# A change to a kernel

A Trainium2 kernel in raw Bass. Each change is traced through the code before it is run; then its result is given, and at the end why.

## The inputs

From the reference program:

~~~python
D_MODEL = 1024
BATCH = 1
SEQ = 128
DEPTH = 2
DEC_BATCH = 1
DEC_SEQ = 256
PAST_LEN = 128
GRID_W = 64
GDN_HEADS = 4
GDN_DK = 128
GDN_DV = 128
GDN_W = GDN_HEADS * GDN_DV
SHORT_CONV = 5
GDN_CHUNK = 64
GLA_HEADS = 4
GLA_DK = 64
GLA_DV = 128
GLA_KW = GLA_HEADS * GLA_DK
GLA_VW = GLA_HEADS * GLA_DV
GLA_RANK = 16
GLA_TAU = 16.0
GLA_CHUNK = 64
DIFF_HEADS = 4
DIFF_DH = 64
DIFF_VD = 2 * DIFF_DH
DIFF_QW = DIFF_HEADS * 2 * DIFF_DH
DIFF_VW = DIFF_HEADS * DIFF_VD
Q_BLOCK = 128
ROPE_THETA = 10000.0
MIX_W = 512
N_BRANCH = 3
N_EXPERTS = 16
N_GROUPS = 4
GROUP_SIZE = N_EXPERTS // N_GROUPS
TOP_K = 2
D_FF = 512
ALPHA = (2 * DEPTH) ** 0.25
BETA_INIT = (8 * DEPTH) ** -0.25
EPS = 1e-6
IN_SIZES = (3 * GDN_W, GDN_W, 2 * GDN_HEADS, 2 * GDN_HEADS,
            GLA_KW, GLA_KW, GLA_VW, GLA_VW, 2 * GLA_RANK,
            DIFF_QW, DIFF_QW, DIFF_VW, N_BRANCH * D_MODEL)
IN_SPLITS = tuple(sum(IN_SIZES[:i + 1]) for i in range(len(IN_SIZES) - 1))
D_IN = sum(IN_SIZES)
~~~

The reference program's inputs, by name, type and shape:

~~~text
x_prompt: float32 [1, 128, 1024]
x_sample: float32 [1, 256, 1024]
c: float32 [1, 1024]
state_gdn: float32 [1, 2, 2, 4, 128, 128]
state_gla: float32 [1, 2, 2, 4, 64, 128]
cache_k: float32 [1, 2, 128, 4, 128]
cache_v: float32 [1, 2, 128, 4, 128]
c_ctx: float32 [1024]
w_mod: float32 [2, 1024, 6144]
b_mod: float32 [2, 6144]
w_in: float32 [2, 1024, 8240]
gdn_conv: float32 [2, 5, 1536]
gdn_a_log: float32 [2, 2, 4]
gdn_dt_bias: float32 [2, 2, 4]
gdn_norm: float32 [2, 128]
gla_w_gate: float32 [2, 2, 16, 256]
gla_b_gate: float32 [2, 2, 256]
gla_norm: float32 [2, 128]
diff_lambda: float32 [2, 4, 64]
diff_norm: float32 [2, 128]
w_branch: float32 [2, 3, 512, 1024]
w_out: float32 [2, 1024, 1024]
ln_g: float32 [2, 2, 1024]
ln_b: float32 [2, 2, 1024]
router_w: float32 [1024, 16]
router_b: float32 [16]
exp_w_gate: float32 [2, 16, 1024, 512]
exp_w_up: float32 [2, 16, 1024, 512]
exp_w_down: float32 [2, 16, 512, 1024]
~~~

## The kernel

This version passes the check below. Parts that the changes do not touch are left out, as marked.

~~~python
from contextlib import ExitStack
import concourse.bass as bass
import numpy as np
from concourse import mybir
F32 = mybir.dt.float32
U32 = mybir.dt.uint32
ALU = mybir.AluOpType
ACT = mybir.ActivationFunctionType
AX = mybir.AxisListType
P = 128
D = 1024
KC = D // P
DEPTH = 2
SEQ, DEC = 128, 256
T = (SEQ + DEC) // P
TOK = T * P
H = 4
W5 = 512
GLA_DK = 64
HALF = 64
RANK = 16
DH = 64
PAST = 128
KEYS = DEC + PAST
TAPS = 5
E = 16
NG = 4
ALPHA = (2 * DEPTH) ** 0.25
EPS = 1e-6
TAU = 16.0
DIR = 2
LEVELS = 7
CW = TOK + 2
COL = (0, SEQ + 2, SEQ + 2 + P)
IN_COL = dict(qkv=0, z=1536, ba=2048, gqk=2064, gv=2576, r=3088, lr=3600, dq=3632, dk=4144, dv=4656, merge=5168)
RING = 3
SLOTS = 64
MORE = TOK * 2 // SLOTS
JOBS = E + MORE + 2
PAIRS_MAX = (E + MORE) // 2
EP = E + 1
CHUNK_W = KC * W5
PAIRS = ((0, 0), (1, 2), (2, 1))
def lam_init(l):
    return 0.8 - 0.6 * float(np.exp(-0.3 * l))
# ... lines 46 to 71 left out
    for half, where in enumerate((pos // 64, pos % 64)):
# ... lines 73 to 81 left out
def program(nc, a, consts, y_prompt, y_sample, new_gdn, new_gla, new_k, new_v):
    order, place, dense_end = [], {}, []
    _, cwhere = constants()
    with ExitStack() as ctx:
        def sb(name, width, parts=P):
            return ctx.enter_context(nc.sbuf_tensor(name, [parts, width], F32))
        sems = {}
        def sem(name):
            if name not in sems:
                sems[name] = ctx.enter_context(nc.semaphore(name))
            return sems[name]
# ... lines 93 to 119 left out
        lnp, mtmp = tail[:, 0:2 * D], tail[:, 2 * D:]
# ... lines 121 to 124 left out
        banks = [ctx.enter_context(nc.psum_tensor(f"bank{b}", [P, W5], F32)) for b in range(8)]
# ... lines 126 to 128 left out
        def c(name, a0=None, a1=None):
            at, w = cwhere[name]
            return cst[:, at + (a0 or 0):at + (w if a1 is None else a1)]
        def fan(ap, n):
            return ap.unsqueeze(1).broadcast_to([ap.shape[0], n, ap.shape[-1]])
        def wide(ap, w):
            return ap.unsqueeze(2).broadcast_to([ap.shape[0], ap.shape[1], w])
        xv = x[:, :].rearrange("p (t d) -> p t d", t=T)
        xtv = xt[:, :].rearrange("p (k t) -> p k t", k=KC)
        gatev = gate[:, :].rearrange("p (c d) -> p c d", c=2)
# ... lines 139 to 147 left out
        yacc = proj[:, T * D:].rearrange("p (t d) -> p t d", t=T)
# ... lines 149 to 164 left out
        jobs = ctx.enter_context(nc.sbuf_tensor("jobs", [1, 3 * JOBS + 1 + DEPTH], mybir.dt.int32))
        def col(at, n):
            return small[:, at:at + n]
        BETA, GG, GC, TOTC, EGC, ETOT, ETAIL, BEGC = (24 * n for n in range(8))
        AB, EXPA, LAM, LPROD, SS, RS, NM, SUMP, RP, ST, MV, RTR, GSEL, NMR = 192, 216, 224, 228, 360, 376, 392, 396, 400, 228, 428, 440, 1062, 1068
# ... lines 170 to 173 left out
        def take(pe, key):
            b = turn[0] % 7
            turn[0] += 1
            if filled[b]:
                pe.wait_ge(bank_free[b], filled[b])
            filled[b] += 1
            fills[key] = (b, filled[b], 0)
            return banks[b], bank_full[b]
        def full(eng, key, e=None):
            b, n, turn_ = fills[key]
            eng.wait_ge(bank_full[b], n if e is None else e * turn_ + n)
            return banks[b], bank_free[b]
        def drained(eng, key, e=None, back=0):
            b, n, turn_ = fills[key]
            eng.wait_ge(bank_free[b], n - back * turn_ if e is None else e * turn_ + (n - back * turn_))
        def arrived(eng, key, e=None):
            if key not in place:
                place[key] = len(order)
                order.append(key)
            n = place[key]
            first = 16 * (n // RING + 1)
            eng.wait_ge(slot_in[n % RING], first if e is None else e * 32 + first)
            return n % RING
        GD = dict(dt=0, a=1, lt=2, m=3, x=4, xt=5, y=6)
        def gd(d, name, h=None):
            at = (d * len(GD) + GD[name]) * W5
            return u_gdn[:, at:at + W5] if h is None else u_gdn[:, at + h * P:at + (h + 1) * P]
        def square(m):
            return u_gdn[:, m % 2 * 388:m % 2 * 388 + CW]
        def conv_out(m):
            return u_gdn[:, 776 + m % 2 * 388:776 + m % 2 * 388 + CW]
        def st_out(d):
            return s_gla[:, d * W5:(d + 1) * W5]
        def glog(t, d):
            return u_gla[:, t * W5 + d * 256:t * W5 + (d + 1) * 256]
        GL = dict(q_in=3, k_in=4, q_dec=5, k_tail=6)
        def gl(name):
            return u_gla[:, GL[name] * W5:(GL[name] + 1) * W5]
        gl_qz, gl_k, gl_dec = u_gla[:, 3584:4608], u_gla[:, 4608:5120], u_gla[:, 5120:5632]
        gl_ln = u_gla[:, 5632:6144]
        def gla_at(d):
            return tail[:, d * W5:(d + 1) * W5]
        def gla_state(p, d):
            at = (min(p, 1) * DIR + d) * W5
            return s_gla[:, at:at + W5]
        def gla_gt(p):
            return col(1030 + 8 * p, 8)
        dk_all = u_att[:, 1024:3072].rearrange("p (h k) -> p h k", h=H)
        def dq_z(s, h):
            return u_att[:, s * W5 + h * P:s * W5 + (h + 1) * P]
        def dp(n, s):
            at = 3072 + (n % 2 * 2 + s) * KEYS
            return u_att[:, at:at + KEYS]
        def dw(i):
            return u_att[:, 4608 + i * KEYS:4608 + (i + 1) * KEYS]
        def dwt(i):
            return u_att[:, 5376 + i * KEYS:5376 + (i + 1) * KEYS]
        EXPERT_BANKS = dict(out=(0, 1), gate=(2,), up=(3,), gather=(4, 5), turned=(6,), back=(7, 0, 1, 2, 3, 4),
                            choice=(5,))
        def made(eng, name, n, k=0):
            b = EXPERT_BANKS[name]
            eng.wait_ge(sem(f"expert_{name}_full"), n * len(b) + (k + 1))
            return banks[b[k]], sem(f"expert_{name}_free")
        def used(eng, name, n, k=0):
            ahead = len(EXPERT_BANKS["back"]) if name == "back" else 0
            eng.wait_ge(sem(f"expert_{name}_free"), n * len(EXPERT_BANKS[name]) + (k + 1 + ahead))
        def added(eng, n, k):
            eng.wait_ge(sem("expert_back_free"), n * len(EXPERT_BANKS["back"]) + (k + 1))
        W_AT, X_AT, S_AT, TURNS_AT, BEFORE_AT = 0, JOBS, 2 * JOBS, 3 * JOBS, 3 * JOBS + 1
        def before_layer(eng, l):
            if l == 0:
                return 0
            eng.wait_ge(sem("jobs_listed"), l)
            return eng.value_load(jobs[0:1, BEFORE_AT + l:BEFORE_AT + l + 1], min_val=E // 2, max_val=l * PAIRS_MAX)
        def turns_of(eng, l):
            eng.wait_ge(sem("jobs_listed"), l + 1)
            return eng.value_load(jobs[0:1, TURNS_AT:TURNS_AT + 1], min_val=E // 2 - 1, max_val=PAIRS_MAX - 1)
        def level_count(l, p, d, v):
            return ((l * 3 + p) * LEVELS + v) * DIR + d + 1
        def silu(act, l, m):
            act.wait_ge(sem("conv_done"), l * 12 + m + 1)
            act.activation(qk[:, m, 0:CW], conv_out(m), ACT.Silu).then_inc(sem("silu_done"), 1)
        def gate_in(act, name, l, v):
            for t in range(T):
                ps, free = full(act, (name, l, t))
                act.activation(v[:, t, :], ps[:, :], ACT.Silu).then_inc(free, 1)
        chosen = col(RTR + 480, 48)
        def branch_root(act, l, br):
            act.wait_ge(sem("branch_var"), l * 3 + br + 1)
            act.activation(col(SS, 12), col(SS, 12), ACT.Sqrt).then_inc(sem("branch_std"), 1)
        def branch_ot(act, l, br):
            for h in range(H):
                ps, free = full(act, ("ot", l, br, h))
                act.activation(ot[:, br * 4 + h, :], ps[:, 0:TOK], ACT.Copy).then_inc(free, 1)
        block = ctx.enter_context(nc.Block())
        def batch(l, p, d):
            return (l * 3 + p) * 2 + d
        @block.tensor
        def _(pe):
# ... lines 273 to 279 left out
            def tokens_product(key, l, w_of, width=W5, scale_key=None):
                for t in range(T):
                    ps, ready = take(pe, (key, l, t))
                    for k in range(KC):
                        mm = pe.matmul(ps[:, 0:width], xtv[:, k, t * P:(t + 1) * P], w_of(k),
                                       start=(k == 0), stop=(k == KC - 1))
                    mm.then_inc(ready, 1)
            def transpose_x(l, which):
                for k in range(KC):
                    ps, ready = take(pe, ("xt", l, which, k))
                    for t in range(T):
                        if k == 0:
                            n = (l * 2 + which) * T
                            if n:
                                pe.wait_ge(sem("x_ready"), n - T + t + 1)
                            elif t == 0:
                                pe.wait_ge(sem("x_in"), 32)
# ... lines 297 to 299 left out
            def finish_branch(l, br):
                pe.wait_ge(sem("branch_normed"), l * 3 + br + 1)
                for h in range(H):
                    ps, ready = take(pe, ("ot", l, br, h))
                    for t in range(T):
                        mm = pe.transpose(ps[:, t * P:(t + 1) * P], ov[:, t, h * P:(h + 1) * P], c("ident"))
                    mm.then_inc(ready, 1)
            def mod_rows(l, j):
                slot = arrived(pe, ("mod", l, j))
                ps, ready = take(pe, ("modrow", l, j))
                for k in range(KC):
                    part = k % 4 * 32
                    mm = pe.matmul(ps[part:part + 32, :], scv[:, k, :], ring_in[slot][:, k, :], start=(k < 4), stop=(k >= 4))
                mm.then_inc(ready, 1)
                chunk_end["mod", l, j] = ("modrow", l, j)
            def mod_columns(l, j):
                drained(pe, ("modrow", l, j))
                if j % 6 == 0 and l * 2 + j // 6:
                    pe.wait_ge(sem("mod_out"), l * 2 + j // 6)
                for b in range(4):
                    at = (l * 48 + j * 4 + b) * 2
                    mm = pe.matmul(mod_bank[:, at:at + 2], mrow[:, b * P:(b + 1) * P], c("fold", 0, 2), start=True, stop=True)
                if j % 6 == 5:
                    mm.then_inc(sem("mod_done"), 1)
            def narrow_rows(ps, cleared, w_of):
                if cleared:
                    pe.wait_ge(sem("narrow_cleared"), cleared)
                for k in range(KC):
                    w = w_of(k)
                    part = k % 4 * 32
                    mm = pe.matmul(ps[part:part + w.shape[-1], 0:TOK], w, xtv[:, k, :], start=(k < 4), stop=(k >= 4))
                return mm
            def fold_tokens(key, copied):
                ps, ready = take(pe, key)
                pe.wait_ge(sem("narrow_copied"), copied)
                for t in range(T):
                    mm = pe.matmul(ps[:, t * E:(t + 1) * E], otok[:, t * P:(t + 1) * P], c("fold", 0, E), start=True, stop=True)
                mm.then_inc(ready, 1)
            def gate_rows(l, which):
                pe.wait_ge(sem("mod_out"), l * 2 + which + 1)
                for half in range(2):
                    for cond in range(2):
                        ps, ready = take(pe, ("modg", l, which, half, cond))
                        for b in range(4):
                            i = 16 + 24 * which + half * 4 + b
                            mm = pe.matmul(ps[:, b * P:(b + 1) * P], modv[:, l, i, cond:cond + 1].broadcast_to([P, P]), c("ident"),
                                           start=True, stop=True)
                        mm.then_inc(ready, 1)
# ... lines 348 to 350 left out
            for l in range(DEPTH):
# ... lines 352 to 407 left out
                def heads(ps, lhs, rhs, ready):
                    for h in range(H):
                        mm = pe.matmul(ps[:, h * P:(h + 1) * P], lhs(h), rhs(h), start=True, stop=True)
                    mm.then_inc(ready, 1)
# ... lines 412 to 704 left out
                for b in range(7):
                    pe.wait_ge(bank_free[b], filled[b])
                pe.wait_ge(sem("mod_out"), min(l * 2 + 3, DEPTH * 2))
                before = before_layer(pe, l)
                def chunk(q, j):
                    pe.wait_ge(sem(f"expert_chunk{j % RING}_in"), q * 64 + 32 * (j // RING + 1))
                    slot = (first_slot + j) % RING
                    return ring[:, slot * CHUNK_W:(slot + 1) * CHUNK_W].rearrange("p (u k n) -> p u k n", u=2, k=4)
                def gather(q):
                    pe.wait_ge(sem("hot"), q + (l + 1))
                    for half, b in enumerate(EXPERT_BANKS["gather"]):
                        for k in range(4):
                            for t in range(T):
                                at = (half * 4 + k) * P
                                mm = pe.matmul(banks[b][:, k * P:(k + 1) * P], htok[:, t, at:at + P],
                                               hot[:, t, :, :].rearrange("p u s -> p (u s)"), start=(t == 0), stop=(t == T - 1))
                        mm.then_inc(sem("expert_gather_full"), 1)
                def hidden(q, name, first_chunk):
                    ps = banks[EXPERT_BANKS[name][0]]
                    for part in range(2):
                        w = chunk(q, first_chunk + part)
                        for k in range(4):
                            for u in range(2):
                                at = (part * 4 + k) * P + u * SLOTS
                                mm = pe.matmul(ps[u * SLOTS:(u + 1) * SLOTS, :], xg[:, at:at + SLOTS], w[:, u, k, :],
                                               start=(part == k == 0), stop=(part == 1 and k == 3))
                        mm.then_inc(sem("expert_chunk_used") if part == 0 else sem(f"expert_{name}_full"), 1)
                def turned(q):
                    used(pe, "up", q)
                    ps = banks[EXPERT_BANKS["turned"][0]]
                    for m in range(4):
                        mm = pe.transpose(ps[:, m * P:(m + 1) * P], hact[:, m * P:(m + 1) * P], c("ident"))
                    mm.then_inc(sem("expert_turned_full"), 1)
                def choice(q):
                    pe.wait_ge(sem("hot_gated"), q + 1)
                    ps = banks[EXPERT_BANKS["choice"][0]]
                    for t in range(T):
                        mm = pe.transpose(ps[:, t * P:(t + 1) * P], hotg[:, t, :, :].rearrange("p u s -> p (u s)"), c("ident"))
                    mm.then_inc(sem("expert_choice_full"), 1)
                def output(q):
                    used(pe, "turned", q)
                    for half in range(2):
                        w = chunk(q, 4 + half)
                        for m in range(4):
                            for u in range(2):
                                at = m * P + u * SLOTS
                                mm = pe.matmul(banks[EXPERT_BANKS["out"][half]][u * SLOTS:(u + 1) * SLOTS, :], ht[:, at:at + SLOTS],
                                               w[:, u, m, :], start=(m == 0), stop=(m == 3))
                        mm.then_inc(sem("expert_out_full"), 1)
                def back(q, bank_wait):
                    used(pe, "choice", q)
                    used(pe, "out", q, 1)
                    for k in range(2 * T):
                        bank_wait(k)
                        pe.matmul(banks[EXPERT_BANKS["back"][k]][:, :], hott[:, k // 2 * P:(k // 2 + 1) * P],
                                  oe[:, k % 2 * W5:(k % 2 + 1) * W5], start=True, stop=True)\
                            .then_inc(sem("expert_back_full"), 1)
# ... lines 762 to 770 left out
                with pe.Fori(0, turns) as i:
# ... lines 772 to 783 left out
                    def bank_wait(k):
                        if k == 0:
                            added(pe, n, 0)
                        elif k == 3:
                            used(pe, "gate", n + 1)
                        elif k == 4:
                            used(pe, "up", n + 1)
                        elif k == 5:
                            used(pe, "gather", n + (l + 2), 0)
                    back(n, bank_wait)
                    used(pe, "gather", n + (l + 2), 1)
                    choice(n + 1)
# ... lines 796 to 802 left out
        def _(sp):
# ... lines 804 to 817 left out
            def load(key):
                name, l, j = key
                slot = place[key] % RING
                sp.dma_start((ring_dn if name == "branch" else ring_in)[slot], source[name](l, j)).then_inc(slot_in[slot], 16)
            def load_pair(l, j, experts):
                slot = (dense_end[l] + j) % RING
                for u, e in enumerate(experts):
                    part = j % 2
                    if j < 4:
                        src = rows(a["exp_w_gate" if j < 2 else "exp_w_up"][l, e])[:, part * 4:(part + 1) * 4, :]
                    else:
                        src = rows(a["exp_w_down"][l, e])[:, :, part * W5:(part + 1) * W5]
                    at = slot * CHUNK_W + u * CHUNK_W // 2
                    sp.dma_start(ring[:, at:at + CHUNK_W // 2].rearrange("p (k n) -> p k n", k=4), src)\
                        .then_inc(sem(f"expert_chunk{j % RING}_in"), 16)
            def pair_used(j, q):
                if j == 0:
                    sp.wait_ge(sem("expert_up_full"), q + 1)
                elif j in (1, 2):
                    sp.wait_ge(sem("expert_out_full"), q * 2 + j)
                elif j == 4:
                    sp.wait_ge(sem("expert_gate_full"), q + 1)
                else:
                    sp.wait_ge(sem("expert_chunk_used"), q * 2 + (1 if j == 3 else 2))
            def reusable(n):
                full(sp, chunk_end[order[n]])
            for l in range(DEPTH):
                first = dense_end[l - 1] if l else 0
                for n in range(first, dense_end[l]):
                    if l == 0 and n == RING:
                        sp.dma_start(cst[:, P + 32:], consts[:, P + 32:]).then_inc(sem("consts_in"), 16)
                        sp.dma_start(xv[:, 0, :], a["x_prompt"][0]).then_inc(sem("x_in"), 16)
                        sp.dma_start(xv[:, 1:3, :], a["x_sample"][0].rearrange("(t p) d -> p t d", p=P)).then_inc(sem("x_in"), 16)
                    if l and n < first + RING:
                        pair_used(n - first, last)
# ... lines 853 to 873 left out
        def _(pool):
            steps = [0]
            def link(ins):
                steps[0] += 1
                ins.then_inc(sem("pool_steps"), 1)
                pool.wait_ge(sem("pool_steps"), steps[0])
# ... lines 880 to 907 left out
            for l in range(DEPTH):
                if l:
                    pool.wait_ge(sem("experts_done"), l)
                for at in (0, 130, 388):
                    ins = pool.memset(qk[:, :, at:at + 2], 0.0)
                    if at == 388:
                        ins.then_inc(sem("pads"), 1)
                def ln_params(which):
                    if which:
                        pool.wait_ge(sem("x_ready"), (l * 2 + which) * T)
                    else:
                        pool.wait_ge(sem("branch_normed"), l * 3 + 3)
                    for i, name in enumerate(("ln_g", "ln_b")):
                        pool.dma_start(lnp[:, i * D:(i + 1) * D], a[name][l, which].partition_broadcast(P)).then_inc(sem("ln_in"), 16)
                for m in range(8):
                    pool.wait_ge(sem("silu_done"), l * 12 + m + 1)
# ... lines 924 to 927 left out
                def scale_gate(i):
                    name, v, at = (("z", zv, 16), ("r", rv, 144))[i]
                    if i == 0 and l == 0:
                        pool.wait_ge(sem("norms_in"), 16 * 3 * DEPTH)
                    drained(pool, (name, l, T - 1))
                    vv = v.rearrange("p t (h w) -> p (t h) w", h=H)
                    pool.tensor_tensor(vv, vv, fan(par[:, l * 656 + at:l * 656 + at + P], T * H), ALU.mult)\
                        .then_inc(sem("gates_scaled"), 1)
# ... lines 936 to 988 left out
                for d in range(DIR):
                    drained(pool, ("gla_ds", l, 0, d, 1))
                    for hh in range(2):
                        rows_ = slice(hh * 64, hh * 64 + 64)
                        pool.dma_start(new_gla[0, l, d].rearrange("(a b) k e -> b k a e", b=2)[hh],
                                       gla_state(0, d)[rows_, :].rearrange("p (a b e) -> p a b e", a=2, b=2)[:, :, hh, :])\
# ... lines 995 to 1003 left out
                ln_params(1)
            pool.wait_ge(sem("x_ready"), DEPTH * 2 * T)
            pool.dma_start(y_prompt[0], xv[:, 0, :]).then_inc(sem("outputs"), 16)
            pool.dma_start(y_sample[0].rearrange("(t p) d -> p t d", p=P), xv[:, 1:3, :]).then_inc(sem("outputs"), 16)
            pool.wait_ge(sem("outputs"), 16 * (2 * DEPTH + 2))
            pool.wait_ge(sem("kv_out"), 32 * DEPTH)
            pool.wait_ge(sem("gla_out"), 64 * DEPTH)
        @block.scalar
        def _(act):
            steps = [0]
            def link(ins):
                steps[0] += 1
                ins.then_inc(sem("act_steps"), 1)
                act.wait_ge(sem("act_steps"), steps[0])
            def root(at, n, name, k):
                act.wait_ge(sem(name + "_var"), k)
                act.activation(col(at, n), col(at, n), ACT.Sqrt).then_inc(sem(name + "_std"), 1)
            def centre(l, which):
                n = l * 2 + which
                root(RS, T, "ln", n + 1)
                act.wait_ge(sem("ln_factors"), n + 1)
                for t in range(T):
                    act.activation(xv[:, t, :], xv[:, t, :], ACT.Identity, bias=col(NMR + t, 1), scale=col(RS + t, 1))\
                        .then_inc(sem("ln_centred"), 1)
            def gates_out(l, which):
                if which:
                    drained(act, (("outl", 1), l, T - 1))
                elif l:
                    act.wait_ge(sem("x_ready"), l * 2 * T)
                for half in range(2):
                    for cond in range(2):
                        ps, free = full(act, ("modg", l, which, half, cond))
                        act.activation(gatev[:, cond, half * W5:(half + 1) * W5], ps[:, :], ACT.Copy).then_inc(free, 1)
            ps, free = full(act, "cond")
            act.wait_ge(sem("condition_padded"), 1)
            act.activation(scol[:, :].rearrange("p (k c) -> p k c", k=KC)[:, :, 0:2], ps[:, 0:16].rearrange("p (c k) -> p k c", c=2),
                           ACT.Silu).then_inc(free, 1)
            def narrow_in(n):
                act.wait_ge(sem("narrow_rows"), n)
                act.activation(otok[:, 0:TOK], mod_bank[:, 0:TOK], ACT.Copy).then_inc(sem("narrow_copied"), 1)
            def mod_rows_in(l, j):
                ps, free = full(act, ("modrow", l, j))
                act.activation(mrow[:, :], ps[:, :], ACT.Copy).then_inc(free, 1)
            for l in range(DEPTH):
# ... lines 1048 to 1077 left out
                act.wait_ge(sem("eps_set"), 1)
                act.activation(u_gdn[0:8, 1552:1552 + CW], ps[0:8, 0:CW], ACT.Sqrt, bias=small[0:8, 1010:1011]).then_inc(free, 1)
                gate_in(act, "z", l, zv)
                act.wait_ge(sem("decay_sums"), l + 1)
# ... lines 1082 to 1113 left out
                for t in range(T):
# ... lines 1115 to 1120 left out
                    link(act.activation(gl_ln, gl_ln, ACT.Exp, scale=-1.0))
                    act.activation(gl_ln, gl_ln, ACT.Ln, bias=1.0).then_inc(sem("gla_ln"), 1)
                gate_in(act, "r", l, rv)
                for p in range(3):
# ... lines 1125 to 1160 left out
                for m in range(T * H + 2):
                    if m < T * H:
# ... lines 1163 to 1176 left out
                        for s in range(2):
                            ps, free = full(act, ("sc", l, m, s))
                            act.wait_ge(sem("neg_max"), 2 * n + s + 1)
                            act.activation(dp(n, s)[:, 0:nk], ps[:, 0:nk], ACT.Exp, bias=col(NM + n % 2 * 2 + s, 1), scale=DH ** -0.5,
                                           accum_out=col(SUMP + n % 2 * 2 + s, 1)).then_inc(free, 1)
                        if l + 1 < DEPTH and h == 1:
# ... lines 1183 to 1190 left out
                if l + 1 < DEPTH:
                    mod_rows_in(l + 1, 4)
                branch_root(act, l, 2)
                branch_ot(act, l, 2)
                for s in range(3):
                    for half in range(2):
                        for t in range(T):
                            ps, free = full(act, (("mergel", 2 * s + half), l, t))
                            if s == half == t == 0:
                                act.wait_ge(sem("kv_out"), 32 * (l + 1))
                            if s and half == 0 and t == 0:
                                drained(act, ("branch", l, s - 1, T - 1, 1))
                            act.activation(mg[:, t, half * W5:(half + 1) * W5], ps[:, :], ACT.Sigmoid).then_inc(free, 1)
                        if s == half == 0 and l + 1 < DEPTH:
                            mod_rows_in(l + 1, 5)
                for k in range(KC):
                    ps, free = full(act, ("mixt", l, k))
                    act.activation(xtv[:, k, :], ps[:, 0:TOK], ACT.Copy).then_inc(free, 1)
                gates_out(l, 1)
                centre(l, 0)
                narrow_in(l * 2 + 2)
                for t in range(T):
                    for half in range(2):
                        ps, free = full(act, ("htok", l, t, half))
                        act.activation(htok[:, t, half * W5:(half + 1) * W5], ps[:, :], ACT.Copy).then_inc(free, 1)
                    if t == 0:
                        ps, free = full(act, ("router", l))
                        act.activation(col(RTR, 48), ps[:, 0:48], ACT.Sigmoid).then_inc(free, 1)
                before = before_layer(act, l)
                def tokens_in(q):
                    for half in range(2):
                        ps, free = made(act, "gather", q + l, half)
                        act.activation(xg[:, half * W5:(half + 1) * W5], ps[:, :], ACT.Copy).then_inc(free, 1)
                def gate_silu(q):
                    ps, free = made(act, "gate", q)
                    act.activation(ag, ps[:, :], ACT.Silu).then_inc(free, 1)
                def turned_in(q):
                    ps, free = made(act, "turned", q)
                    act.activation(ht, ps[:, :], ACT.Copy).then_inc(free, 1)
                def choice_in(q):
                    ps, free = made(act, "choice", q)
                    act.activation(hott, ps[:, 0:TOK], ACT.Copy).then_inc(free, 1)
                def output_in(q):
                    for half in range(2):
                        ps, free = made(act, "out", q, half)
                        act.activation(oe[:, half * W5:(half + 1) * W5], ps[:, :], ACT.Copy).then_inc(free, 1)
                tokens_in(before)
# ... lines 1238 to 1243 left out
                    n = i + before
                    output_in(n)
                    gate_silu(n + 1)
                    tokens_in(n + 2)
                    turned_in(n + 1)
                    choice_in(n + 1)
                output_in(turns + before)
                centre(l, 1)
        @block.vector
        def _(dve):
            steps = [0]
            def link(ins):
                steps[0] += 1
                ins.then_inc(sem("dve_steps"), 1)
                dve.wait_ge(sem("dve_steps"), steps[0])
            def statistics(t, half):
                ins = dve.bn_stats(col(ST + t * 12 + half * 6, 6), xv[:, t, half * W5:(half + 1) * W5])
                link(ins)
            def layer_norm(l, which):
                n = l * 2 + which
                for t in range(T):
                    link(dve.bn_aggr(col(MV + 2 * t, 2), col(ST + t * 12, 12)))
                mv = col(MV, 2 * T).rearrange("p (t s) -> p t s", s=2)
                dve.tensor_scalar(col(RS, T), mv[:, :, 1], EPS, None, ALU.add).then_inc(sem("ln_var"), 1)
                dve.wait_ge(sem("ln_std"), n + 1)
                link(dve.reciprocal(col(RS, T), col(RS, T)))
                dve.scalar_tensor_tensor(out=col(NMR, T), in0=mv[:, :, 0], scalar=-1.0, in1=col(RS, T),
                                         op0=ALU.mult, op1=ALU.mult).then_inc(sem("ln_factors"), 1)
                dve.wait_ge(sem("ln_in"), 32 * (n + 1))
                def weight(t):
                    dve.wait_ge(sem("ln_centred"), n * T + t + 1)
                    dve.tensor_tensor(xv[:, t, :], xv[:, t, :], lnp[:, 0:D], ALU.mult).then_inc(sem("ln_weighted"), 1)
                def bias(t):
                    dve.wait_ge(sem("ln_weighted"), n * T + t + 1)
                    dve.tensor_tensor(xv[:, t, :], xv[:, t, :], lnp[:, D:2 * D], ALU.add).then_inc(sem("x_ready"), 1)
                weight(0)
                for t in range(1, T):
                    weight(t)
                    bias(t - 1)
                bias(T - 1)
            def modulate(l, which):
                shift, scale = (0, 8) if which == 0 else (24, 32)
                dve.wait_ge(sem("mod_out"), l * 2 + which + 1)
                for k in range(KC):
                    ps, free = full(dve, ("xt", l, which, k))
                    dve.tensor_scalar(xtv[:, k, 0:SEQ], ps[:, 0:SEQ], modv[:, l, scale + k, 0:1], modv[:, l, shift + k, 0:1],
                                      ALU.mult, ALU.add)
                    dve.tensor_scalar(xtv[:, k, SEQ:], ps[:, SEQ:TOK], modv[:, l, scale + k, 1:2], modv[:, l, shift + k, 1:2],
                                      ALU.mult, ALU.add).then_inc(free, 1)
            def finish(l, br):
                o12 = otok[:, :].rearrange("p (n w) -> p n w", w=P)
                sq = (u_gdn, u_gla, u_att)[br][:, 0:T * W5]
                link(dve.tensor_tensor(sq, otok[:, :], otok[:, :], ALU.mult))
                link(dve.tensor_reduce(col(SS, 12), sq.rearrange("p (n w) -> p n w", w=P), AX.X, ALU.add))
                dve.tensor_scalar(col(SS, 12), col(SS, 12), 1.0 / P, EPS, ALU.mult, ALU.add).then_inc(sem("branch_var"), 1)
                dve.wait_ge(sem("branch_std"), l * 3 + br + 1)
                link(dve.reciprocal(col(SS, 12), col(SS, 12)))
                if br == 2:
                    link(dve.tensor_scalar(col(SS, 12), col(SS, 12), 1.0 - lam_init(l), None, ALU.mult))
# ... lines 1303 to 1306 left out
                else:
                    dve.tensor_tensor(o12, o12, fan(par[:, l * 656 + 272:l * 656 + 400], 12), ALU.mult).then_inc(sem("branch_normed"), 1)
            def mod_out(l, which):
                dve.wait_ge(sem("mod_done"), l * 2 + which + 1)
                at = l * 48 + which * 24
                dve.tensor_tensor(modt[:, 2 * at:2 * at + 48].rearrange("p (i c) -> p i c", c=2),
                                  mod_bank[:, 2 * at:2 * at + 48].rearrange("p (i c) -> p i c", c=2),
                                  wide(bcol[:, at:at + 24], 2), ALU.add).then_inc(sem("mod_out"), 1)
# ... lines 1315 to 1318 left out
            for at in (8, 32, 56, 80):
                link(dve.tensor_scalar(bcol[:, at:at + 8], bcol[:, at:at + 8], 1.0, None, ALU.add))
            dve.memset(col(1010, 1), EPS).then_inc(sem("eps_set"), 1)
            for l in range(DEPTH):
                if l == 0:
# ... lines 1324 to 1350 left out
                drained(dve, ("ss", l))
                dve.reciprocal(u_gdn[0:8, 1552:1552 + CW], u_gdn[0:8, 1552:1552 + CW]).then_inc(sem("norms_inverse"), 1)
                for m in range(8):
                    ps, free = full(dve, ("norm", l, m))
# ... lines 1355 to 1364 left out
                def h4(ap):
                    return ap.rearrange("p (h i) -> p h i", h=H)
# ... lines 1367 to 1459 left out
                for t in range(T):
                    ps, free = full(dve, ("glog", l, t))
                    dve.wait_ge(sem("gla_ln"), l * T + t + 1)
                    dve.scalar_tensor_tensor(out=u_gla[:, t * W5:(t + 1) * W5], in0=ps[:, :], scalar=0.0, in1=gl_ln,
                                             op0=ALU.min, op1=ALU.subtract).then_inc(free, 1)
                seen = set()
                for p, tiles in enumerate(PAIRS):
# ... lines 1467 to 1568 left out
                for s in range(3):
                    for t in range(T):
                        for half in range(2):
                            cut = slice(half * W5, (half + 1) * W5)
                            ps, free = full(dve, ("branch", l, s, t, half))
                            drained(dve, (("mergel", 2 * s + half), l, t))
# ... lines 1575 to 1580 left out
                                ins = dve.tensor_tensor(mix[:, t, cut], mix[:, t, cut], tmp, ALU.add)
                                if s == 2 and t == T - 1 and half == 1:
                                    ins.then_inc(sem("mixed"), 1)
                                else:
                                    link(ins)
                if l + 1 < DEPTH:
                    mod_out(l + 1, 0)
                dve.wait_ge(sem("mod_out"), min(l * 2 + 3, DEPTH * 2))
                dve.memset(mod_bank[:, 0:TOK], 0.0).then_inc(sem("narrow_cleared"), 1)
                drained(dve, ("modg", l, 0, 1, 1))
                for half in range(2):
                    for t in range(T):
                        cut = slice(half * W5, (half + 1) * W5)
                        ps, free = full(dve, (("outl", half), l, t))
                        dve.tensor_tensor(tmp, gatev[:, min(t, 1), cut], ps[:, :], ALU.mult).then_inc(free, 1)
                        drained(dve, (("outl", half), l, t))
                        link(dve.scalar_tensor_tensor(out=xv[:, t, cut], in0=xv[:, t, cut], scalar=ALPHA, in1=tmp, op0=ALU.mult, op1=ALU.add))
                        statistics(t, half)
                layer_norm(l, 0)
                modulate(l, 1)
                sc, bi, cm, eq, rk, gs, gr = (RTR + at for at in (0, 48, 96, 288, 480, 528, 540))
                drained(dve, ("router", l))
                dve.wait_ge(sem("router_in"), 32)
                link(dve.tensor_tensor(col(bi, 48).rearrange("p (t e) -> p t e", t=T), col(sc, 48).rearrange("p (t e) -> p t e", t=T),
                                       fan(rbias[:, :], T), ALU.add))
                def ranks(src, n, dst):
                    v = col(src, 4 * n).rearrange("p (g f) -> p g f", g=n)
                    other = v.unsqueeze(2).broadcast_to([P, n, 4, 4])
                    own = v.unsqueeze(3).broadcast_to([P, n, 4, 4])
                    a4 = col(cm, 16 * n).rearrange("p (g e f) -> p g e f", g=n, e=4)
                    b4 = col(eq, 16 * n).rearrange("p (g e f) -> p g e f", g=n, e=4)
                    link(dve.tensor_tensor(a4, other, own, ALU.is_gt))
                    link(dve.tensor_tensor(b4, other, own, ALU.is_equal))
                    b3 = col(eq, 16 * n).rearrange("p (g w) -> p g w", g=n)
                    link(dve.tensor_tensor(b3, b3, fan(c("before"), n), ALU.mult))
                    link(dve.tensor_tensor(col(cm, 16 * n), col(cm, 16 * n), col(eq, 16 * n), ALU.add))
                    link(dve.tensor_reduce(col(dst, 4 * n), col(cm, 16 * n).rearrange("p (a f) -> p a f", f=4), AX.X, ALU.add))
# ... lines 1618 to 1624 left out
                link(dve.tensor_tensor(col(sc, 48).rearrange("p (g f) -> p g f", f=4), col(sc, 48).rearrange("p (g f) -> p g f", f=4),
                                       wide(col(gr, 12), 4), ALU.mult))
                link(dve.tensor_reduce(col(RS, T), col(sc, 48).rearrange("p (t e) -> p t e", t=T), AX.X, ALU.add))
                link(dve.reciprocal(col(RS, T), col(RS, T)))
                gates = col(cm, T * EP).rearrange("p (t e) -> p t e", t=T)
                places = col(cm + T * EP, T * EP).rearrange("p (t e) -> p t e", t=T)
                link(dve.memset(col(cm, T * EP), 0.0))
                link(dve.memset(col(cm + T * EP, T * EP), -1.0))
                link(dve.tensor_tensor(gates[:, :, 0:E], col(sc, 48).rearrange("p (t e) -> p t e", t=T), wide(col(RS, T), E), ALU.mult))
                dve.tensor_scalar(chosen, col(sc, 48), 0.0, None, ALU.is_gt).then_inc(sem("chosen"), 1)
                dve.memset(proj[:, T * D:2 * T * D], 0.0)
# ... lines 1636 to 1644 left out
                def pick(q, experts, firsts):
                    for u in range(2):
                        e = bass.ds(experts[u], 1)
                        dve.tensor_copy(gsel[:, :, u:u + 1], gates[:, :, e])
                        ins = dve.tensor_tensor(hot[:, :, u, :], fan(c("slots")[:, bass.ds(firsts[u], SLOTS)], T),
                                                places[:, :, e].broadcast_to([P, T, SLOTS]), ALU.is_equal)
                    ins.then_inc(sem("hot"), 1)
                def weigh(q):
                    dve.wait_ge(sem("hot"), q + (l + 1))
                    for u in range(2):
                        ins = dve.tensor_tensor(hotg[:, :, u, :], hot[:, :, u, :], wide(gsel[:, :, u], SLOTS), ALU.mult)
                    ins.then_inc(sem("hot_gated"), 1)
                def multiply(q):
                    used(dve, "gate", q)
                    ps, free = made(dve, "up", q)
                    dve.tensor_tensor(hact, ag, ps[:, :], ALU.mult).then_inc(free, 1)
                def add(q):
                    for k in range(2 * T):
                        ycut = yacc[:, k // 2, k % 2 * W5:(k % 2 + 1) * W5]
                        added(dve, q, k)
                        ps, free = made(dve, "back", q, k)
                        dve.tensor_tensor(ycut, ycut, ps[:, :], ALU.add).then_inc(free, 1)
# ... lines 1667 to 1681 left out
                link(dve.tensor_scalar(jc, jc, 1.0, float(SLOTS), ALU.add, ALU.mult))
                link(dve.tensor_scalar(jc, jc, float(TOK - SLOTS), 0.0, ALU.min, ALU.max))
                pairs, total = otok[0:1, 2 * W5 + nj * (E + 2):2 * W5 + nj * (E + 3)], small[0:1, 1060:1061]
                link(dve.tensor_scalar(pairs, idx, 2.0, None, ALU.mult))
# ... lines 1686 to 1692 left out
                link(dve.tensor_copy(jobs[0:1, X_AT + E:X_AT + JOBS], je))
                link(dve.tensor_scalar(je, je, float(E - 1), None, ALU.min))
                link(dve.tensor_copy(jobs[0:1, W_AT + E:W_AT + JOBS], je))
                link(dve.tensor_copy(jobs[0:1, S_AT + E:S_AT + JOBS], jc))
# ... lines 1697 to 1704 left out
                    .then_inc(sem("jobs_listed"), 1)
                turns = turns_of(dve, l)
                made(dve, "gather", before + l, 1)
                dve.wait_ge(sem("hot_gated"), before + 1)
                pick(before + 1, (2, 3), (0, 0))
                multiply(before)
                with dve.Fori(0, turns) as i:
                    n = i + before
                    made(dve, "choice", n)
                    weigh(n + 1)
                    made(dve, "gather", n + (l + 1), 1)
                    experts, firsts = ([dve.value_load(jobs[0:1, bass.ds(i * 2 + (at + 4 + u), 1)], min_val=0, max_val=top)
                                        for u in range(2)] for at, top in ((X_AT, E), (S_AT, TOK - SLOTS)))
                    dve.wait_ge(sem("hot_gated"), n + 2)
                    pick(n + 2, experts, firsts)
                    multiply(n + 1)
                    add(n)
                last = turns + before
                add(last)
                used(dve, "back", last, 2 * T - 1)
                drained(dve, ("modg", l, 1, 1, 1))
                for t in range(T):
                    link(dve.tensor_tensor(yacc[:, t, :], yacc[:, t, :], gatev[:, min(t, 1), :], ALU.mult))
                    link(dve.scalar_tensor_tensor(out=xv[:, t, :], in0=xv[:, t, :], scalar=ALPHA, in1=yacc[:, t, :], op0=ALU.mult, op1=ALU.add))
                    for half in range(2):
                        statistics(t, half)
                layer_norm(l, 1)
_INS = ["x_prompt", "x_sample", "c", "state_gdn", "state_gla", "cache_k", "cache_v", "c_ctx", "w_mod", "b_mod", "w_in",
        "gdn_conv", "gdn_a_log", "gdn_dt_bias", "gdn_norm", "gla_w_gate", "gla_b_gate", "gla_norm", "diff_lambda",
        "diff_norm", "w_branch", "w_out", "ln_g", "ln_b", "router_w", "router_b", "exp_w_gate", "exp_w_up", "exp_w_down"]
_OUTS = [("y_prompt", (1, SEQ, D)), ("y_sample", (1, DEC, D)), ("new_gdn", (1, DEPTH, 2, H, P, P)),
         ("new_gla", (1, DEPTH, 2, H, GLA_DK, P)), ("new_k", (1, DEPTH, SEQ, H, P)), ("new_v", (1, DEPTH, SEQ, H, P))]
def kernel(**inputs):
    import numpy as _np
    import concourse.bacc as _bacc
    from concourse import mybir as _mybir
    from concourse.bass_utils import run_bass_kernel_spmd as _run
    nc = _bacc.Bacc("TRN2", target_bir_lowering=False, num_devices=1)
    arrays = {f"in_{n}": _np.ascontiguousarray(inputs[n]) for n in _INS}
    arrays["in_consts"] = constants()[0]
    dram = {n: nc.dram_tensor(n, v.shape, _mybir.dt.from_np(v.dtype), kind="ExternalInput").ap() for n, v in arrays.items()}
    outs = [nc.dram_tensor(n, shape, F32, kind="ExternalOutput").ap() for n, shape in _OUTS]
    program(nc, {n: dram[f"in_{n}"] for n in _INS}, dram["in_consts"], *outs)
    r = _run(nc, [arrays], core_ids=[0])
    return tuple(r.results[0][n] for n, _ in _OUTS)
~~~

## The check

Each version is built for the chip and then run in the instruction-level simulator with its race detector on. The run must end, and the outputs must be finite and agree with the reference within bounds. A version can fail by a data race, a semaphore race, a deadlock, NaN or inf, wrong values, a read of memory that it has not written, or a refusal by the build. The simulator fills memory that was never written with NaN and refuses most reads of bytes that still belong to an earlier tile.

## Change 1, to the kernel above

~~~diff
--- before.py
+++ after.py
@@ -1020,9 +1020,9 @@
                 act.activation(col(at, n), col(at, n), ACT.Sqrt).then_inc(sem(name + "_std"), 1)
             def centre(l, which):
                 n = l * 2 + which
-                root(RS, T, "ln", n + 1)
-                act.wait_ge(sem("ln_factors"), n + 1)
                 for t in range(T):
+                    root(RS + t, 1, "ln", n * T + t + 1)
+                    act.wait_ge(sem("ln_factors"), n * T + t + 1)
                     act.activation(xv[:, t, :], xv[:, t, :], ACT.Identity, bias=col(NMR + t, 1), scale=col(RS + t, 1))\
                         .then_inc(sem("ln_centred"), 1)
             def gates_out(l, which):
@@ -1259,28 +1259,22 @@
             def statistics(t, half):
                 ins = dve.bn_stats(col(ST + t * 12 + half * 6, 6), xv[:, t, half * W5:(half + 1) * W5])
                 link(ins)
-            def layer_norm(l, which):
-                n = l * 2 + which
-                for t in range(T):
-                    link(dve.bn_aggr(col(MV + 2 * t, 2), col(ST + t * 12, 12)))
-                mv = col(MV, 2 * T).rearrange("p (t s) -> p t s", s=2)
-                dve.tensor_scalar(col(RS, T), mv[:, :, 1], EPS, None, ALU.add).then_inc(sem("ln_var"), 1)
-                dve.wait_ge(sem("ln_std"), n + 1)
-                link(dve.reciprocal(col(RS, T), col(RS, T)))
-                dve.scalar_tensor_tensor(out=col(NMR, T), in0=mv[:, :, 0], scalar=-1.0, in1=col(RS, T),
+            def variance(n, t):
+                link(dve.bn_aggr(col(MV + 2 * t, 2), col(ST + t * 12, 12)))
+                dve.tensor_scalar(col(RS + t, 1), col(MV + 2 * t + 1, 1), EPS, None, ALU.add).then_inc(sem("ln_var"), 1)
+            def factors(n, t):
+                dve.wait_ge(sem("ln_std"), n * T + t + 1)
+                link(dve.reciprocal(col(RS + t, 1), col(RS + t, 1)))
+                dve.scalar_tensor_tensor(out=col(NMR + t, 1), in0=col(MV + 2 * t, 1), scalar=-1.0, in1=col(RS + t, 1),
                                          op0=ALU.mult, op1=ALU.mult).then_inc(sem("ln_factors"), 1)
-                dve.wait_ge(sem("ln_in"), 32 * (n + 1))
-                def weight(t):
-                    dve.wait_ge(sem("ln_centred"), n * T + t + 1)
-                    dve.tensor_tensor(xv[:, t, :], xv[:, t, :], lnp[:, 0:D], ALU.mult).then_inc(sem("ln_weighted"), 1)
-                def bias(t):
-                    dve.wait_ge(sem("ln_weighted"), n * T + t + 1)
-                    dve.tensor_tensor(xv[:, t, :], xv[:, t, :], lnp[:, D:2 * D], ALU.add).then_inc(sem("x_ready"), 1)
-                weight(0)
-                for t in range(1, T):
-                    weight(t)
-                    bias(t - 1)
-                bias(T - 1)
+            def weight(n, t):
+                if t == 0:
+                    dve.wait_ge(sem("ln_in"), 32 * (n + 1))
+                dve.wait_ge(sem("ln_centred"), n * T + t + 1)
+                dve.tensor_tensor(xv[:, t, :], xv[:, t, :], lnp[:, 0:D], ALU.mult).then_inc(sem("ln_weighted"), 1)
+            def bias(n, t):
+                dve.wait_ge(sem("ln_weighted"), n * T + t + 1)
+                dve.tensor_tensor(xv[:, t, :], xv[:, t, :], lnp[:, D:2 * D], ALU.add).then_inc(sem("x_ready"), 1)
             def modulate(l, which):
                 shift, scale = (0, 8) if which == 0 else (24, 32)
                 dve.wait_ge(sem("mod_out"), l * 2 + which + 1)
@@ -1596,7 +1590,11 @@
                         drained(dve, (("outl", half), l, t))
                         link(dve.scalar_tensor_tensor(out=xv[:, t, cut], in0=xv[:, t, cut], scalar=ALPHA, in1=tmp, op0=ALU.mult, op1=ALU.add))
                         statistics(t, half)
-                layer_norm(l, 0)
+                        if half == 1:
+                            variance(l * 2, t)
+                            factors(l * 2, t)
+                            weight(l * 2, t)
+                            bias(l * 2, t)
                 modulate(l, 1)
                 sc, bi, cm, eq, rk, gs, gr = (RTR + at for at in (0, 48, 96, 288, 480, 528, 540))
                 drained(dve, ("router", l))
@@ -1723,12 +1721,22 @@
                 add(last)
                 used(dve, "back", last, 2 * T - 1)
                 drained(dve, ("modg", l, 1, 1, 1))
+                n = l * 2 + 1
                 for t in range(T):
                     link(dve.tensor_tensor(yacc[:, t, :], yacc[:, t, :], gatev[:, min(t, 1), :], ALU.mult))
+                    if t:
+                        factors(n, t - 1)
                     link(dve.scalar_tensor_tensor(out=xv[:, t, :], in0=xv[:, t, :], scalar=ALPHA, in1=yacc[:, t, :], op0=ALU.mult, op1=ALU.add))
                     for half in range(2):
                         statistics(t, half)
-                layer_norm(l, 1)
+                    variance(n, t)
+                    if t:
+                        weight(n, t - 1)
+                factors(n, T - 1)
+                bias(n, 0)
+                bias(n, 1)
+                weight(n, T - 1)
+                bias(n, T - 1)
 _INS = ["x_prompt", "x_sample", "c", "state_gdn", "state_gla", "cache_k", "cache_v", "c_ctx", "w_mod", "b_mod", "w_in",
         "gdn_conv", "gdn_a_log", "gdn_dt_bias", "gdn_norm", "gla_w_gate", "gla_b_gate", "gla_norm", "diff_lambda",
         "diff_norm", "w_branch", "w_out", "ln_g", "ln_b", "router_w", "router_b", "exp_w_gate", "exp_w_up", "exp_w_down"]
~~~

### Trace

1. The hunks, in order.
- ScalarE `centre`: one `root(RS, T, "ln", n + 1)` and one `ln_factors` wait become three of each, at counts `n * T + t + 1`, on one column of `RS`.
- VectorE `layer_norm` is split into `variance`, `factors`, `weight` and `bias`, per tile. Buffers are `ST`, `MV`, `RS`, `NMR`, `lnp` and `xv`; semaphores are `ln_var`, `ln_std`, `ln_factors`, `ln_in`, `ln_centred`, `ln_weighted` and `x_ready`.
- VectorE attention-side loop: `layer_norm(l, 0)` after the loop becomes four calls inside it, when `half == 1`.
- VectorE expert-side loop: `layer_norm(l, 1)` becomes calls staggered by one tile.

2. Counts. Do the new increments match the new waits? Each norm `n` now gives `ln_var` three increments (`variance`, t = 0, 1, 2), `ln_std` three (`root`) and `ln_factors` three. For n = 0 the waits are 1, 2, 3; for n = 1 they are 4, 5, 6; for n = 3, the last, they are 10, 11, 12. `root` waits `sem(name + "_var")` at k = `n * T + t + 1`, and each `factors` waits for `ln_std` at the same number. Totals are 12 each over DEPTH * 2 norms. The counts agree. `ln_centred`, `ln_weighted` and `x_ready` keep three per norm, in tile order.

3. Columns. With RS = 376, MV = 428, ST = 228 and NMR = 1068, tile t uses 376 + t, 428 + 2t and 429 + 2t, 228 + 12t to 239 + 12t, and 1068 + t. The old strided views `mv[:, :, 0]` and `mv[:, :, 1]` named the same mean and variance columns. Every operand is an SBUF [128, 1] fp32 column, and `scalar_tensor_tensor` has equal shapes. `bn_aggr` is linked before `tensor_scalar` reads `MV`, and the reciprocal is linked before `NMR` is formed. No unwritten column is read.

4. ScalarE data dependencies. Does the activation on `xv[:, t, :]` read finished factors? It waits `ln_factors`, incremented by the instruction that writes `NMR + t`; the linked reciprocal completed before that. The Trainium skill's PSUM page says engine-attached updates fire on completion, so the wait covers both columns. The square root's `RS + t` passes through VectorE and returns the same way. This holds.

5. Expert-side order, n = 1. At t = 0: multiply, residual, statistics, `variance(1, 0)` makes `ln_var` 4. At t = 1: multiply, then `factors(1, 0)` waits `ln_std` 4, which ScalarE supplies in `centre(l, 1)` after `output_in(turns + before)`. That last output was already needed by `back` and consumed by `add(last)`, so ScalarE is not held there by VectorE. Then the residual on tile 1, statistics, `variance(1, 1)`, and `weight(1, 0)` waiting `ln_centred` 4. At t = 2: `factors(1, 1)`, statistics, `variance(1, 2)`, `weight(1, 1)`. Afterwards `factors(1, 2)`, `bias` 0 and 1, `weight` 2, `bias` 2. `ln_weighted` reaches 4, 5, 6 before each `bias` that asks for it. The centred tile is always one VectorE has linked, so nothing collides in `xv`. No cycle here.

6. `ln_in`. `weight(n, 0)` waits `32 * (n + 1)` before the first use of `lnp` in each norm. The pool loads for n = 0 follow `branch_normed` 3, and for n = 1 follow `x_ready` 3, so no load overwrites `lnp` while norm 0 still uses it. This closes.

7. Attention-side loop, l = 0, n = 0. The half = 0 trips (t = 0, 1, 2) take the banks of `("outl", 0)` and release them, with statistics only. At half = 1, t = 0: VectorE reads `gatev` and the bank of `(("outl", 1), 0, 0)`, releases it, links the residual and statistics, then `variance(0, 0)` makes `ln_var` 1. Next comes `factors(0, 0)`: `dve.wait_ge(sem("ln_std"), n * T + t + 1)`, that is 1. Who raises `ln_std` to 1, and can that engine get there?

8. `ln_std` is raised by `root` inside ScalarE's `centre(l, 0)`. The printed ScalarE order is the `mixt` copies, then `gates_out(l, 1)`, then `centre(l, 0)`. The first action of `gates_out(l, 1)` is `if which: drained(act, (("outl", 1), l, T - 1))`. With T = 3 that is the key `(("outl", 1), 0, 2)`: ScalarE waits until `bank_free[b]` reaches the fill number recorded for it by `take`.

9. Who makes that release? The attention-side loop's `dve.tensor_tensor(tmp, gatev[:, min(t, 1), cut], ps[:, :], ALU.mult).then_inc(free, 1)` at half = 1, t = 2. Could another release raise the count early? `take` adds one to `filled[b]` per fill and waits for all earlier fills of that bank before refilling it; the printed readers release once per fill. So the count falls short until this very reader finishes. Left-out lines hold other readers, but an extra release there would already break the reuse protection that `take` gives.

10. The cycle then is: VectorE at half = 1, t = 0 waits for `ln_std` 1; ScalarE must pass `gates_out(l, 1)` to supply it; `gates_out` waits for VectorE's product at half = 1, t = 2; VectorE issues that only two trips later. The instruction streams are in order, so neither engine can skip ahead. In the earlier version all three tiles were drained before `layer_norm(l, 0)` waited on ScalarE, which is why the gate wait was harmless. The wait itself guards `gatev`, whose old contents VectorE still multiplies by at t = 1 and 2.

11. Does anything else break the cycle? PE having filled the bank does not help, since the wait is on the free side. SyncE and GpSimd do not touch `ln_std` in the printed lines. The cycle is independent of timing: if VectorE arrives first or ScalarE arrives first, both stop. It is met in layer 0.

12. Weighing. The renumbered semaphores, columns and expert-side staggering all hold, and no race or bad value was found before this point. The attention-side calls inside the half = 1 loop form a certain circular wait between VectorE and ScalarE, on every schedule. The forecast is a deadlock at the first norm.

Verdict before the run: it deadlocks (chance of passing: 2 in 100).

### Result

The version deadlocked.

~~~text
DeadlockException: Deadlock detected!
simulate(): machine quiescent with 42 timeline(s) still parked — deadlock:
  core 0 I-2603: parked on SemWait { wait: SyncWait { sync_type: semaphore, id: 149, ant_name: Some("x_ready"), wait_mode: sem_ge_imm, wait_value: Some(1), wait_reg: None }, receive_overhead_ns: 29 }
  core 0 I-2627: parked on DeviceAc
~~~

## Trying a fix

Steps 7 to 10 found it. Semaphore `x_ready`, wait value 1, fits PE's `transpose_x(0, 1)` at t = 0; `bias(0, 0)` never arrives. The rest is cut. Swapping ScalarE's two calls keeps both the per-tile norm and `gatev`'s guard; the expert side has no such gate.

~~~diff
--- before.py
+++ after.py
@@ -1207,6 +1207,6 @@
                     ps, free = full(act, ("mixt", l, k))
                     act.activation(xtv[:, k, :], ps[:, 0:TOK], ACT.Copy).then_inc(free, 1)
+                centre(l, 0)
                 gates_out(l, 1)
-                centre(l, 0)
                 narrow_in(l * 2 + 2)
                 for t in range(T):
~~~

`centre(l, 0)` now answers every `ln_var` increment before ScalarE waits on the last `outl` release, so the cycle opens. The new risk is the four `modg` banks staying full longer. The passing version already released none before all `outl` products, and PE had to fill them before norm 0 finished, so no new bank cycle appears. Counts are unchanged. Left-out GpSimd code placing `ln_params(0)` is the main residual risk. Chance of passing: 88 in 100.

The patched version passed the check.

The run confirms that swapping ScalarE's two calls removes the deadlock; the patched version was not run on a chip. The patch cures the fault: `gates_out(l, 1)` keeps its `drained` wait, so `gatev` stays guarded, and every VectorE line of the change stays. It gives up the early gate copies, which now queue behind all three tiles' centring. The forecast's `ln_params(0)` risk rested on left-out lines; the run met no failure there.

## Why change 1 failed

The deciding rule comes from the code: engine streams run in order, so two waits deadlock when each needs an increment queued behind the other. In the passing kernel VectorE drained all three tiles before `layer_norm(l, 0)` asked ScalarE for anything, so the same ScalarE order was safe.

A chip would hang too (not run): the code's two waits cannot be met, and the Trainium skill's page on debugging hangs lists unsatisfiable semaphore waits as a cause.

The trace in hindsight. The trace's forecast was right, and steps 7 to 10 decided it. The result settles step 9's question whether some other release could satisfy the `bank_free` wait early: none did. That step leaned partly on left-out readers. Step 3's "Every operand is an SBUF [128, 1] fp32 column" is too wide: `bn_aggr` reads twelve columns and writes two. The failure did not turn on it. The patched version keeps the counts of step 2, the columns of step 3 and the expert-side stagger of step 5 as the change wrote them. Its pass supports all three together; no run tested any of them alone. The failing run did not reach the stagger.

To carry over. When a cross-engine round trip is moved into a per-tile loop, check what the answering engine waits for ahead of its answer: a wait for something that the asking engine does only later in the loop, harmless when the round trip comes after the loop, closes a cycle inside it.
